# A change to a kernel

A Trainium2 kernel in Tile. Each change is traced through the code before it is run; then its result is given, and at the end why.

## The inputs

From the reference program:

~~~python
D_MODEL = 1024
BATCH = 1
SEQ = 256
DEPTH = 2
GRID_W = 64
CTX_LEN = 256
EPS = 1e-6
N_HEADS = 8
Q_LORA = 384
KV_LORA = 256
QK_NOPE = 64
QK_ROPE = 32
V_HEAD = 64
ROPE_BASE = 10000.0
Q_BLOCK = 128
ATTN_SCALE = (QK_NOPE + QK_ROPE) ** -0.5
HY_WIDTH = 512
HY_EMB = 17
HY_FILTER_HIDDEN = 64
HY_DECAY_MIN = -math.log(1e-2) / 1.5
HY_DECAY_MAX = -math.log(1e-2) / 0.3
D_FF = 2816
N_EXPERTS = 8
TOP_K = 2
N_DENSE = (DEPTH + 1) // 2
N_MOE = DEPTH // 2
KV_START = Q_LORA
HY_START = KV_START + KV_LORA + QK_ROPE
GATE_START = HY_START + 3 * HY_WIDTH
IN_COLS = GATE_START + 2 * D_MODEL
kernel_name = 'hybrid_mla_hyena_moe_dit_trunk'
~~~

The reference program's inputs, by name, type and shape:

~~~text
x: float32 [1, 256, 1024]
c: float32 [1, 1024]
ctx: float32 [1, 256, 1024]
c_ctx: float32 [1024]
w_mod: float32 [2, 1024, 6144]
b_mod: float32 [2, 6144]
norm1_g: float32 [2, 1024]
norm2_g: float32 [2, 1024]
w_in: float32 [2, 1024, 4256]
q_norm_g: float32 [2, 384]
kv_norm_g: float32 [2, 256]
w_uq: float32 [2, 384, 768]
w_uk: float32 [2, 256, 512]
w_uv: float32 [2, 256, 512]
hy_short_w: float32 [2, 3, 1536]
hy_short_b: float32 [2, 1536]
hy_w1: float32 [2, 17, 64]
hy_b1: float32 [2, 64]
hy_w2: float32 [2, 64, 64]
hy_b2: float32 [2, 64]
hy_w3: float32 [2, 64, 1024]
hy_freq: float32 [2, 64]
hy_decay: float32 [2, 2, 512]
hy_bias: float32 [2, 512]
w_br_attn: float32 [2, 512, 1024]
w_br_hy: float32 [2, 512, 1024]
w_out: float32 [2, 1024, 1024]
ffn_w_gate: float32 [1, 1024, 2816]
ffn_w_up: float32 [1, 1024, 2816]
ffn_w_down: float32 [1, 2816, 1024]
moe_router: float32 [1, 1024, 8]
moe_w_gate: float32 [1, 8, 1024, 2816]
moe_w_up: float32 [1, 8, 1024, 2816]
moe_w_down: float32 [1, 8, 2816, 1024]
final_g: float32 [1024]
~~~

## The kernel

This version passes the check below. Parts that the changes do not touch are left out, as marked.

~~~python
import math
from contextlib import ExitStack
import numpy as np
import concourse.bass as bass
import concourse.tile as tile
from concourse import mybir
F32 = mybir.dt.float32
F32R = mybir.dt.float32r
I32 = mybir.dt.int32
AF = mybir.ActivationFunctionType
OP = mybir.AluOpType
AX = mybir.AxisListType.X
D = 1024
DFF = 2816
NE = 8
EPS = 1e-6
SCALE = 96 ** -0.5
KV0, HY0, GT0 = 384, 672, 2208
# ... lines 19 to 21 left out
C2 = float(np.float32(np.int64((TWO_PI - C1) * 2 ** 21) / 2.0 ** 21))
# ... lines 23 to 30 stand in the diff
    w = (2 * np.arange(n, dtype=np.float64)[None, :] + 1) * math.pi / 512.0
# ... lines 32 to 35 left out
    col = np.tile(np.arange(64, dtype=np.float32), 4)
# ... lines 37 to 39 left out
    ss = np.concatenate([-sin, sin], 1)
# ... lines 41 to 45 left out
    tt = np.linspace(0.0, 1.0, n, dtype=f32)[:, None]
# ... lines 47 to 57 left out
    def __init__(self, nc, specs, raws, outs, look):
        self.nc, self.specs, self.raws, self.outs, self.look = nc, specs, raws, outs, look
        self.made, self.used, self.ready = 0, 0, {}
# ... lines 61 to 63 left out
        key, n, loads, parts = self.specs[i]
        raw = self.raws()
        for lo, hi, src, shape in loads:
# ... lines 67 to 80 left out
    def take(self, key, held=0):
        i = self.used
        self.used += 1
        assert self.specs[i][0] == key, (self.specs[i][0], key)
        while self.made < len(self.specs) and self.made <= i + self.look - held:
            self.make()
        return self.ready.pop(i)
def trunk(ctx, tc, T, out, dump=None, stop=None):
    nc = tc.nc
    dump = dump or (lambda *a: None)
    consts = ctx.enter_context(tc.tile_pool(name="consts", bufs=1))
    slots = ctx.enter_context(tc.tile_pool(name="slots", bufs=1))
    small = ctx.enter_context(tc.tile_pool(name="small", bufs=1))
# ... lines 94 to 100 left out
    banks, held = list(range(8)), set()
    def PS(hold=None):
        k = next(b for b in banks if b not in held)
        banks.remove(k)
        banks.append(k)
        if hold is not None:
            held.add(k)
            hold.append(k)
        return psum.tile([128, 512], F32, name=nm("ps"), tag=f"bank{k}")
    def release(hold):
        held.difference_update(hold)
        hold.clear()
    free = list(range(N_SLOT))
    class Slot:
        def __init__(self, k, t):
            self.k, self.t = k, t
    def slot(dtype, shape=None, name="s"):
        k = free.pop(0)
        t = slots.tile([128] + list(shape or [2048]), dtype, name=nm(name), tag=f"slot{k}")
        return Slot(k, t)
    def drop(*ss):
        for s in ss:
            free.append(s.k)
    def tmp(tag, shape, dtype=F32, bufs=2):
        return small.tile([128] + list(shape), dtype, name=nm(tag), tag=tag, bufs=bufs)
    def f(ap):
        return ap.bitcast(F32)
    def mm(o, l, r, a, b):
        pe.matmul(o, l, r, start=a, stop=b)
    def mm3(o, lh, ll, rh, rl, a, b):
        pe.matmul(o, lh, rh, start=a, stop=False)
        pe.matmul(o, lh, rl, start=False, stop=False)
        pe.matmul(o, ll, rh, start=False, stop=b)
# ... lines 134 to 138 left out
    def split(h, l, src):
        act.activation(h, src, AF.Copy)
        dve.tensor_tensor(l, src, f(h), OP.subtract)
    def row_bcast(t, off, n):
        return bass.AP(tensor=t.tensor, offset=t.offset + off, ap=[[0, 128], [1, n]])
    def wap(w, r0, nk, c0, ncol):
        return w[r0:r0 + nk * 128, c0:c0 + ncol].rearrange("(k p) c -> p k c", p=128)
    misc = consts.tile([128, 274], F32, name="misc")
    act.dma_start(out=misc, in_=T["k_misc"][:, 0:274])
    ident, krope = misc[:, 0:128], misc[:, 128:256].rearrange("p (a b) -> p a b", a=2)
# ... lines 149 to 151 left out
    ones_r = consts.tile([128, 128], F32R, name="ones_r")
    dve.tensor_copy(ones_r, ones)
# ... lines 154 to 160 stand in the diff
        cond = tmp("t2", [512], bufs=3)
        nc.sync.dma_start(out=cond[0:8, 0:128], in_=T["c"].rearrange("a (k p) -> (a k) p", p=128))
        nc.sync.dma_start(out=cond[8:16, 0:128], in_=T["c_ctx"].rearrange("(k p) -> k p", p=128))
        act.activation(cond[0:16, 128:256], cond[0:16, 0:128], AF.Silu)
# ... lines 165 to 194 stand in the diff
    def raw_next():
        ri[0] += 1
# ... lines 197 to 201 left out
    def qk_parts(h, raw, l):
        res = []
# ... lines 204 to 209 left out
        res.append((h[:, 768:1024], raw[:, 576:832], l[:, 768:1024]))
        return res
# ... lines 212 to 221 stand in the diff
            specs.append((("qk", l, p), 1024,
                          [(0, 576, wap(T["w_uq"][l], 0, 3, p * 192, 192), 3),
                           (576, 832, wap(T["w_uk"][l], 0, 2, p * 128, 128), 2)], qk_parts))
# ... lines 225 to 239 stand in the diff
                specs.append(((n, l, j), 1024, [(0, 1024, wap(w, 0, 8, c0 + j * 128, 128), 8)], None))
            specs.append((("br", l, j), 1024,
                          [(0, 512, wap(T["w_br_attn"][l], 0, 4, j * 128, 128), 4),
                           (512, 1024, wap(T["w_br_hy"][l], 0, 4, j * 128, 128), 4)], None))
        for cb in range(4):
# ... lines 245 to 255 left out
    ws = Stream(nc, specs, raw_next, hl_next, 2)
    def mod_first(between):
        hold = []
# ... lines 259 to 262 left out
        for kc in range(8):
# ... lines 264 to 277 left out
        p3 = p2.rearrange("p (j r) -> p j r", j=4)
# ... lines 279 to 285 left out
    def mod_task(l, kind, ncond, finish):
        acc = []
        def step(kc):
# ... lines 289 to 292 left out
            for c in range(ncond):
# ... lines 294 to 296 left out
                else:
                    dve.scalar_tensor_tensor(a, raw, condT[:, kc, c:c + 1], a, OP.mult, OP.add)
        steps = [lambda kc=kc: step(kc) for kc in range(8)]
# ... lines 300 to 305 stand in the diff
            p = PS()
            for c in range(ncond):
                for j in range(8):
                    mm(p[:, c * 8 + j:c * 8 + j + 1], acc.t[:, c, j * 128:(j + 1) * 128], ones[:, 0:1], True, True)
            for c in range(ncond):
                dve.tensor_tensor(dst(c), p[:, c * 8:c * 8 + 8], vcol(l, V_BM + kind * 8, 8), OP.add)
        return go
    bc = {}
    def fin_bcast(l, kind, ncond, key, half=0):
        def go(acc):
            if key not in bc:
                bc[key] = slot(F32, [2, 1024], "bc")
            s = bc[key]
# ... lines 319 to 326 stand in the diff
                    mm(p, ones_r, sp.t[:, 0, cc], True, False)
                    mm(p, ones_r, sp.t[:, 1, cc], False, True)
                    dve.tensor_tensor(d[:, cc], p, d[:, cc], OP.add)
                drop(sp)
# ... lines 331 to 339 stand in the diff
        ksh, ksc, vrow = (0, 1, V_N1) if which == 1 else (3, 4, V_N2)
        sh, sc = mod_cols(l, ksh, ncond), mod_cols(l, ksc, ncond)
# ... lines 342 to 347 left out
        bg.extend(mod_task(l, ksc, ncond, fin))
    def rstd_of(ss, n, width):
# ... lines 350 to 367 stand in the diff
            for j in range(2):
# ... lines 369 to 374 left out
        def keep(self):
            ps = [self.transpose(q) for q in range(4)]
            self.nT = slot(F32, [8, 256], "nT")
            for q in range(4):
# ... lines 379 to 404 stand in the diff
        raw = slot(F32, [2, 512], "dft")
# ... lines 406 to 410 left out
    def filter_steps(l, state, q):
        P = {}
        def s0():
# ... lines 414 to 421 left out
            P["dec"] = dec
# ... lines 423 to 429 stand in the diff
            dve.tensor_scalar(k, x, 1.0 / TWO_PI, MAGIC, OP.mult, OP.add)
            dve.tensor_scalar(k, k, MAGIC, None, OP.subtract)
# ... lines 432 to 495 left out
    class Pair:
        def __init__(self, n, name):
            if n == 512:
                self.s = [slot(F32R, [4, 512], name) for _ in range(2)]
                self.h, self.l = self.s[0].t, self.s[1].t
# ... lines 501 to 526 stand in the diff
                act.activation(junk[:, :width], ps[tb][:, :width], AF.Square, accum_out=ss[:, tb:tb + 1])
            rstd_of(ss[:, 0:nb], nb, width)
            res = []
            for tb in range(nb):
# ... lines 531 to 536 stand in the diff
                p = PS()
                for tb in range(nb):
                    pe.transpose(p[:, tb * 128:(tb + 1) * 128], toks[tb][:, kc * 128:(kc + 1) * 128], ident)
                h, lo = dst(kc)
# ... lines 541 to 547 stand in the diff
            if tb < 2:
                t1 = tmp("kr", [2, 32], bufs=1)
                dve.tensor_tensor(t1[:, 0, :], src, krope[:, tb, 0:32], OP.mult)
                dve.tensor_tensor(t1[:, 1, 0:16], src[:, 16:32], krope[:, tb, 32:48], OP.mult)
                dve.tensor_tensor(t1[:, 1, 16:32], src[:, 0:16], krope[:, tb, 48:64], OP.mult)
                dve.tensor_tensor(krp[:, tb], t1[:, 0:1, :].to_broadcast([128, 4, 32]),
# ... lines 554 to 561 stand in the diff
        for tb in range(4):
            pe.transpose(p[:, tb * 128:(tb + 1) * 128], krp[:, tb].rearrange("p a b -> p (a b)"), ident)
# ... lines 564 to 570 stand in the diff
        else:
# ... lines 572 to 575 left out
        def proj_block(key, n):
            wh, wl = (t.rearrange("p (k c) -> p k c", k=8) for t in ws.take(key))
            p = PS()
            for kc in range(8):
                mm3(p[:, :n], wh[:, kc], wl[:, kc], H(kc)[:, :n], L(kc)[:, :n], kc == 0, kc == 7)
            return p
# ... lines 582 to 601 left out
        def next_unit():
# ... lines 603 to 608 stand in the diff
        wh, wl = (t.rearrange("p (k c) -> p k c", k=2) for t in ws.take(("uv", l)))
# ... lines 610 to 690 left out
            ptc = [x[:, 3, :].rearrange("p (k q) -> p k q", k=2) for x in (cq.h, cq.l)]
# ... lines 692 to 698 stand in the diff
                proj_pair(h // 2 + 1)
# ... lines 700 to 706 stand in the diff
        if l == 0:
            drop(qtab)
# ... lines 709 to 719 left out
        for s in range(NS):
            yh, yl = slot(F32R, [2, 2, 512], "Yh"), slot(F32R, [2, 2, 512], "Yl")
            Y.append((yh, yl))
            for kb in range(2):
# ... lines 724 to 731 left out
                for cs, op in ((0, OP.subtract), (1, OP.add)):
                    t1, t2 = tmp("u", [512], bufs=2), tmp("t2", [512], bufs=3)
                    dve.tensor_tensor(t1, zs[0], K.t[:, cs, kb, :], OP.mult)
                    dve.tensor_tensor(t2, zs[1], K.t[:, 1 - cs, kb, :], OP.mult)
                    dve.tensor_tensor(t1, t1, t2, op)
# ... lines 737 to 742 stand in the diff
# ... lines 743 to 755 left out
        drop(Gd, z, x0[0], *[a for y in Y for a in y])
# ... lines 757 to 768 stand in the diff
# ... lines 769 to 778 left out
        nb = 4 if l == 0 else 2
        def piece(cb, i, held=0):
            return [t.rearrange("p (k c) -> p k c", k=4) for t in ws.take(("out", l, cb, i), held)]
        def mms(p, tb, i, w):
            t = slice(tb * 128, (tb + 1) * 128)
            for kk in range(4):
                kc = i * 4 + kk
                mm3(p[:, 0:256], MH(kc)[:, t], ML(kc)[:, t], w[0][:, kk], w[1][:, kk], kc == 0, kc == 7)
        def finish(tb, cb, p):
            c = slice(cb * 256, (cb + 1) * 256)
            add_res(res(tb)[:, c], p[:, 0:256], g(tb)[:, c])
            done(tb, cb)
        for cb in range(3):
# ... lines 792 to 799 left out
        for tb in range(nb):
# ... lines 801 to 804 left out
    def add_res(x, p, g):
        t = tmp("t2", [512], bufs=3)
# ... lines 807 to 814 stand in the diff
    def load_tok(name, q):
        s = slot(F32, [2, 1024], name)
        src = T[name][0] if len(T[name].shape) == 3 else T[name]
        q.dma_start(out=s.t, in_=src.rearrange("(b p) d -> p b d", p=128))
        return s
# ... lines 820 to 873 stand in the diff
    dump("ctx1_0", cs_)
# ... lines 875 to 889 stand in the diff
            return [t.rearrange("p (k c) -> p k c", k=8) for t in ws.take((n, j), held)]
        def mms(p, w, cols):
            for kc in range(8):
                mm3(p[:, cols], w[0][:, kc], w[1][:, kc], H(kc)[:, cols], L(kc)[:, cols], kc == 0, kc == 7)
        ps = [PS(), PS()]
# ... lines 895 to 904 left out
        t = tmp("P", [512], bufs=6)
# ... lines 906 to 912 stand in the diff
    fst = {}
    fsteps = filter_steps(1, fst, pool)
    asplit = [0]
    def next_a():
        i = asplit[0]
        asplit[0] += 1
        if i < 44:
            j, sp = i % 22, sps[i // 2 % 2].t[:, i % 2]
# ... lines 921 to 965 stand in the diff
    pool.dma_start(out=gg.t[:, 0, :], in_=row_bcast(T["final_g"], 0, D))
    dump("x1_1", xs)
# ... lines 968 to 1011 stand in the diff
        dve.tensor_tensor(eq, eq, rev3, OP.mult)
        dve.reduce_max(r, eq, axis=AX)
# ... lines 1014 to 1029 stand in the diff
    mm(p[:, 8:16], ones, mask[:, 0, :], False, True)
# ... lines 1031 to 1041 stand in the diff
    xT = [slot(F32R, [8, 256], "xT") for _ in range(2)]
# ... lines 1043 to 1069 stand in the diff
            return aT1.t[:, 0, fc - 16, :], aT1.t[:, 1, fc - 16, :]
# ... lines 1071 to 1074 left out
        sel, PTs, wslot = {}, {}, {}
# ... lines 1076 to 1082 left out
        def gather(pr):
# ... lines 1084 to 1097 left out
            pt_t = tmp("P", [2, 256], F32R, bufs=6)
            p = PS()
            for e in range(2):
# ... lines 1101 to 1113 stand in the diff
                pend.pop(0)()
        def scatter(e):
            pr, ei = divmod(e, 2)
            PT = PTs[pr]
            def go():
# ... lines 1119 to 1126 left out
        def act_T(fb, a):
            def go():
                p = PS()
                for j in range(2):
                    pe.transpose(p[:, j * 128:(j + 1) * 128], a[:, j * 128:(j + 1) * 128], ident)
                h, lo = AT2(fb)
                split(h, lo, p[:, 0:256].rearrange("p (j s) -> p j s", j=2))
# ... lines 1134 to 1139 stand in the diff
                select(pr + 1)
            for fb in range(11):
                p = PS()
                for i, n in enumerate(("gate", "up")):
                    wh, wl = (t.rearrange("p (k c) -> p k c", k=8) for t in wm.take((n, e, fb)))
                    for kc in range(8):
# ... lines 1146 to 1151 stand in the diff
                pend.append(act_T(fb, a))
            hold = []
            py = [PS(hold), PS(hold)]
            for fb in range(11):
                wh, wl = (t.rearrange("p (k c) -> p k c", k=2) for t in wm.take(("down", e, fb)))
# ... lines 1157 to 1165 left out
            for hh in range(2):
                c = slice(hh * 512, (hh + 1) * 512)
                act.activation(yh.t[:, 0, c], py[hh], AF.Copy, scale=wsl)
                dve.scalar_tensor_tensor(yh.t[:, 1, c], py[hh], wsl, f(yh.t[:, 0, c]), OP.mult, OP.subtract)
# ... lines 1170 to 1188 stand in the diff
       "moe_w_down", "final_g"]
def kernel(**inputs):
# ... lines 1191 to 1193 left out
    arrays, T = {}, {}
    for name, a in [(n, np.ascontiguousarray(inputs[n])) for n in INS] + list(shape_constants().items()):
        arrays[f"in_{name}_dram"] = a
        T[name] = nc.dram_tensor(f"in_{name}_dram", a.shape, mybir.dt.from_np(a.dtype), kind="ExternalInput").ap()
# ... lines 1198 to 1203 left out
~~~

## The check

Each version is built for the chip and then run in the instruction-level simulator with its race detector on. The run must end, and the outputs must be finite and agree with the reference within bounds. A version can fail by a data race, a semaphore race, a deadlock, NaN or inf, wrong values, a read of memory that it has not written, or a refusal by the build. The simulator fills memory that was never written with NaN and refuses most reads of bytes that still belong to an earlier tile. Tile gives a tile its slot at its first write; tiles of one tag take their slots in the order in which the code first writes them, while other ready work may be reordered; a deadlock over slots is found when the kernel is built.

## Change 1, to the kernel above

~~~diff
--- before.py
+++ after.py
@@ -23,8 +23,7 @@
 C3 = TWO_PI - C1 - C2
 PI_LO = 3.1415925
 N_SLOT = 17
-V_N1, V_N2, V_QN, V_KN, V_SW, V_SB, V_HB, V_BM, V_F1, V_F2, V_FR, V_ROWS = \
-    0, 8, 16, 19, 21, 57, 69, 73, 121, 122, 123, 124
+V_N1, V_N2, V_QN, V_KN, V_SB, V_HB, V_F1, V_F2, V_FR, V_SW, V_BM, V_COLS = 0, 8, 16, 19, 21, 33, 37, 38, 39, 40, 76, 124
 def shape_constants():
     n = 256
     t = np.arange(n, dtype=np.float64)[:, None]
@@ -154,7 +153,7 @@
     mhalf = consts.tile([128, 4], F32, name="mhalf")
     dve.memset(mhalf, -0.5)
     condT = consts.tile([128, 8, 2], F32, name="condT")
-    vecs = [consts.tile([128, 128], F32, name=f"vec{l}") for l in range(2)]
+    vecs = consts.tile([128, 2, V_COLS], F32, name="vecs")
     modA = {}
     invS = [consts.tile([128, 4], F32, name=f"invS{l}") for l in range(2)]
     def setup_vectors():
@@ -165,30 +164,38 @@
         p = PS()
         pe.transpose(p[:, 0:16], cond[0:16, 128:256], ident[0:16, 0:16])
         dve.tensor_copy(condT.rearrange("p k c -> p c k"), p[:, 0:16].rearrange("p (c k) -> p c k", c=2))
-    def setup_rows(l, q):
-        rows = tmp("t2", [512], bufs=3)
-        dve.memset(rows[:, 0:128], 0.0)
-        r = rows[:, 0:128]
-        def row(a, src):
-            v = src.rearrange("(k p) -> k p", p=128)
-            q.dma_start(out=r[a:a + v.shape[0]], in_=v)
-        row(V_N1, T["norm1_g"][l])
-        row(V_N2, T["norm2_g"][l])
-        row(V_QN, T["q_norm_g"][l])
-        row(V_KN, T["kv_norm_g"][l])
-        row(V_SW, T["hy_short_w"][l].rearrange("a b -> (a b)"))
-        row(V_SB, T["hy_short_b"][l])
-        row(V_HB, T["hy_bias"][l])
-        row(V_BM, T["b_mod"][l])
-        for a, n in ((V_F1, "hy_b1"), (V_F2, "hy_b2"), (V_FR, "hy_freq")):
-            q.dma_start(out=r[a:a + 1, 0:64], in_=T[n][l:l + 1, :])
+    def setup_rows(q):
+        parts = [[(V_N1, "norm1_g", 8), (V_N2, "norm2_g", 8), (V_QN, "q_norm_g", 3), (V_KN, "kv_norm_g", 2),
+                  (V_SB, "hy_short_b", 12), (V_HB, "hy_bias", 4), (V_F1, "hy_b1", 1), (V_F2, "hy_b2", 1), (V_FR, "hy_freq", 1)],
+                 [(V_SW, "hy_short_w", 36)], [(V_BM, "b_mod", 48)]]
+        loaded = []
+        for part in reversed(parts):
+            rows = tmp("P", [512], bufs=6)
+            if len(part) > 1:
+                dve.memset(rows[:, 0:128], 0.0)
+            n = sum(k for _, _, k in part)
+            a = 0
+            for _, name, k in part:
+                src = T[name]
+                if len(src.shape) == 3:
+                    src = src.rearrange("l a b -> l (a b)")
+                if k == 1:
+                    q.dma_start(out=rows[a:a + 2, 0:64], in_=src)
+                else:
+                    q.dma_start(out=rows[a:a + 2 * k, 0:128], in_=src.rearrange("l (k p) -> (l k) p", p=128))
+                a += 2 * k
+            loaded.append((part, rows, a))
         def fin():
-            p = PS()
-            pe.transpose(p[:, 0:128], r, ident)
-            dve.tensor_copy(vecs[l], p[:, 0:128])
+            for part, rows, n in loaded:
+                p = PS()
+                pe.transpose(p[:, 0:n], rows[0:n, 0:128], ident[0:n, 0:n])
+                a = 0
+                for col, _, k in part:
+                    dve.tensor_copy(vecs[:, :, col:col + k], p[:, a:a + 2 * k].rearrange("p (l k) -> p l k", l=2))
+                    a += 2 * k
         return fin
     def vcol(l, a, n=1):
-        return vecs[l][:, a:a + n]
+        return vecs[:, l, a:a + n]
     raw_t = consts.tile([128, 4, 1024], F32, name="raw")
     hl_t = [consts.tile([128, 2, 1024], F32R, name=f"hl{i}") for i in range(3)]
     ri, hi_i = [0], [0]
@@ -212,10 +219,9 @@
     specs = []
     for l in range(2):
         w = T["w_in"][l]
-        for i in range(4):
-            specs.append((("kv", l, i), 576, [(0, 576, wap(w, i * 256, 2, KV0, 288), 2)], None))
-        for i in range(4):
-            specs.append((("q", l, i), 768, [(0, 768, wap(w, i * 256, 2, 0, 384), 2)], None))
+        for name, c0, n in (("kv", KV0, 288), ("q", 0, 384))[::1 - 2 * l]:
+            for i in range(4):
+                specs.append(((name, l, i), 2 * n, [(0, 2 * n, wap(w, i * 256, 2, c0, n), 2)], None))
         def hy(c):
             specs.append((("hy", l, c), 1024, [(0, 1024, wap(w, 0, 8, HY0 + c * 128, 128), 8)], None))
         def qk(p):
@@ -225,15 +231,16 @@
         hy(0)
         specs.append((("uv", l), 1024, [(0, 1024, wap(T["w_uv"][l], 0, 2, 0, 512), 2)], None))
         qk(0)
-        hy(4)
+        for c in (4, 1):
+            hy(c)
         qk(1)
-        for c in (1, 5):
+        for c in (5, 2):
             hy(c)
         qk(2)
-        for c in (2, 6):
+        for c in (6, 3):
             hy(c)
         qk(3)
-        for c in (3, 7, 8, 9, 10, 11):
+        for c in (7, 8, 9, 10, 11):
             hy(c)
         for j in range(8):
             for n, c0 in (("ga", GT0), ("gh", GT0 + D)):
@@ -300,6 +307,7 @@
         def last():
             finish(acc[0])
             drop(acc[0])
+        last.defer = True
         return steps + [last]
     def fin_feature(l, kind, ncond, dst):
         def go(acc):
@@ -319,8 +327,14 @@
             for c in range(ncond):
                 d = s.t[:, c + half, :]
                 pool.dma_start(out=d, in_=row_bcast(T["b_mod"], l * 6 * D + kind * D, D))
-                sp = slot(F32R, [2, 1024], "bsp")
-                split(sp.t[:, 0], sp.t[:, 1], acc.t[:, c, :])
+            sps = [slot(F32R, [2, 1024], "bsp") for c in range(ncond)]
+            for c in range(ncond):
+                split(sps[c].t[:, 0], sps[c].t[:, 1], acc.t[:, c, :])
+            bg.insert(0, lambda: end(s, sps))
+            bg[0].defer = True
+        def end(s, sps):
+            for c, sp in enumerate(sps):
+                d = s.t[:, c + half, :]
                 for hh in range(2):
                     p = PS()
                     cc = slice(hh * 512, (hh + 1) * 512)
@@ -331,9 +345,12 @@
         return go
     bg = []
     def run_bg(n=1):
-        for _ in range(n):
-            if bg:
+        for i in range(n):
+            if bg and not (i and getattr(bg[0], "defer", False)):
                 bg.pop(0)()
+    def flush_bg():
+        while bg:
+            bg.pop(0)()
     def mod_cols(l, kind, ncond):
         return [consts.tile([128, 8], F32, name=f"mod{kind}_{l}_{c}") for c in range(ncond)]
     def queue_norm_mods(l, which, ncond):
@@ -350,18 +367,24 @@
         dve.tensor_scalar(ss, ss, 1.0 / width, EPS, OP.mult, OP.add)
         pool.tensor_tensor(ss, ss, mhalf[:, 0:n], OP.pow)
     class Norm:
-        def __init__(self, src, b0):
-            self.src, self.c0 = src, b0 * 128
-            self.xn = slot(F32, [2, 1024], "xn")
+        def __init__(self, src, b0, parts):
+            self.src, self.c0, self.parts = src, b0 * 128, parts
+            self.sq = tmp("sq", [2, 4], bufs=3)
             self.ss = tmp("ss", [4], bufs=4)
-            self.nT = None
-        def squares(self):
-            for i in range(2):
-                act.activation(self.xn.t[:, i, :], self.src[:, i, :], AF.Square, accum_out=self.ss[:, i:i + 1])
-        def scale(self):
-            rstd_of(self.ss[:, 0:2], 2, D)
-            for i in range(2):
-                dve.tensor_scalar(self.xn.t[:, i, :], self.src[:, i, :], self.ss[:, i:i + 1], None, OP.mult)
+            self.xn = self.nT = None
+        def squares(self, i, k):
+            n = D // self.parts
+            junk = tmp("P", [512], bufs=6)
+            act.activation(junk[:, :n], self.src[:, i, k * n:(k + 1) * n], AF.Square, accum_out=self.sq[:, i, k:k + 1])
+        def rstd(self, i):
+            v = self.ss[:, i:i + 1]
+            dve.tensor_reduce(v, self.sq[:, i, 0:self.parts], axis=AX, op=OP.add)
+            rstd_of(v, 1, D)
+        def scale(self, i):
+            if self.xn is None:
+                self.xn = slot(F32, [2, 1024], "xn")
+            self.rstd(i)
+            dve.tensor_scalar(self.xn.t[:, i, :], self.src[:, i, :], self.ss[:, i:i + 1], None, OP.mult)
         def transpose(self, q):
             p = PS()
             p3 = p.rearrange("p (j t) -> p j t", j=2)
@@ -379,26 +402,23 @@
                 copy(q, self.nT.t[:, 2 * q:2 * q + 2, :], ps[q])
         def evac(self, q, src, ab, hTh, hTl):
             A, B = ab
+            t, los = tmp("t2", [2, 256], bufs=3), []
             for j in range(2):
                 kc = q * 2 + j
                 h = hTh[kc // 4].t[:, kc % 4, self.c0:self.c0 + 256]
                 lo = hTl[kc // 4].t[:, kc % 4, self.c0:self.c0 + 256]
                 a1, b1 = A[:, kc:kc + 1], B[:, kc:kc + 1]
                 act.activation(h, src[:, j, :], AF.Identity, bias=b1, scale=a1)
-                t = tmp("t2", [512], bufs=3)
-                dve.tensor_scalar(t[:, 0:256], src[:, j, :], a1, b1, OP.mult, OP.add)
-                dve.tensor_tensor(lo, t[:, 0:256], f(h), OP.subtract)
+                dve.tensor_scalar(t[:, j, :], src[:, j, :], a1, b1, OP.mult, OP.add)
+                los.append((lo, t[:, j, :], f(h)))
+            for lo, tj, h in los:
+                dve.tensor_tensor(lo, tj, h, OP.subtract)
         def finish(self, ab, hTh, hTl, between=None):
-            if self.nT is not None:
-                for q in range(4):
-                    self.evac(q, self.nT.t[:, 2 * q:2 * q + 2, :], ab, hTh, hTl)
-                drop(self.nT)
-                return
             ps = [self.transpose(q) for q in range(4)]
             for q in range(4):
                 self.evac(q, ps[q], ab, hTh, hTl)
-                if between and q == 1:
-                    between()
+                if between and q < 2:
+                    between(q)
     def hT_views(hTh, hTl):
         return (lambda kc: hTh[kc // 4].t[:, kc % 4, :]), (lambda kc: hTl[kc // 4].t[:, kc % 4, :])
     def load_dft(name, q=pool):
@@ -423,7 +443,7 @@
             q.dma_start(out=dec.t[:, 0, :], in_=row_bcast(T["hy_decay"], l * 1024, 1024))
             P["F"] = load_dft("k_fwd", q)
         def sine(p, b, o):
-            v = vecs[l][0:64]
+            v = vecs[0:64, l]
             x, k = tmp("t2", [512], bufs=3), tmp("t2", [512], bufs=3)
             x, k = x[0:64, 0:256], k[0:64, 0:256]
             dve.tensor_scalar(x, p[0:64, 0:256], v[:, b:b + 1], v[:, V_FR:V_FR + 1], OP.add, OP.mult)
@@ -501,26 +521,28 @@
             else:
                 self.s = [slot(F32R, [2, 4, 256], name)]
                 self.h, self.l = self.s[0].t[:, 0], self.s[0].t[:, 1]
-    def mixer(l, hTh, hTl, K, hooks):
+    def mixer(l, hTh, hTl, state, hooks, fsteps):
         N = 512 if l == 0 else 256
         NS = N // 256
         H, L = hT_views(hTh, hTl)
         qtab = slot(F32, [4, 512], "qtab")
         pool.dma_start(out=qtab.t[:, 0:2], in_=T["k_qrope"])
         def inproj(name, width, nb):
-            ps = {}
+            ps, hold = {}, []
             for i in range(4):
                 wh, wl = ws.take((name, l, i))
                 wh, wl = (t.rearrange("p (k c) -> p k c", k=2) for t in (wh, wl))
                 for tb in range(nb):
                     if i == 0:
-                        ps[tb] = PS()
+                        ps[tb] = PS(hold)
                     for kk in range(2):
                         kc = i * 2 + kk
                         mm3(ps[tb][:, :width], H(kc)[:, tb * 128:(tb + 1) * 128], L(kc)[:, tb * 128:(tb + 1) * 128],
                             wh[:, kk], wl[:, kk], kc == 0, kc == 7)
-            return ps
-        def norm_cols(ps, nb, width):
+                if i % 2 and fsteps:
+                    fsteps.pop(0)()
+            return ps, hold
+        def norm_cols(ps, hold, nb, width):
             ss = tmp("ss", [4], bufs=4)
             for tb in range(nb):
                 junk = tmp("t2", [512], bufs=3)
@@ -531,6 +553,7 @@
                 t = tmp("P", [512], bufs=6)
                 dve.tensor_scalar(t[:, :width], ps[tb][:, :width], ss[:, tb:tb + 1], None, OP.mult)
                 res.append(t)
+            release(hold)
             return res
         def to_T(toks, nb, nk, gain, dst):
             for kc in range(nk):
@@ -541,7 +564,10 @@
                 g = vcol(l, gain + kc)
                 act.activation(h, p[:, :nb * 128], AF.Copy, scale=g)
                 dve.scalar_tensor_tensor(lo, p[:, :nb * 128], g, f(h), OP.mult, OP.subtract)
-        kv_ps = inproj("kv", 288, 4)
+        cq_tok = None
+        if l == 1:
+            cq_tok = norm_cols(*inproj("q", 384, 2), 2, 384)
+        kv_ps, kv_hold = inproj("kv", 288, 4)
         krp = tmp("t2", [4, 4, 32], bufs=3)
         for tb in range(4):
             src = kv_ps[tb][:, 256:288]
@@ -554,8 +580,9 @@
                                   t1[:, 1:2, :].to_broadcast([128, 4, 32]), OP.add)
             else:
                 dve.tensor_copy(krp[:, tb], src.unsqueeze(1).to_broadcast([128, 4, 32]))
-        ckv_tok = norm_cols(kv_ps, 4, 256)
-        q_ps = inproj("q", 384, N // 128)
+        ckv_tok = norm_cols(kv_ps, kv_hold, 4, 256)
+        if l == 0:
+            q_ps, q_hold = inproj("q", 384, 4)
         ckv = slot(F32R, [2, 2, 512], "ckv")
         kt = slot(F32R, [2, 2, 512], "kt")
         p = PS()
@@ -564,7 +591,8 @@
         for e, r in ((0, slice(64, 128)), (1, slice(0, 64))):
             split(kt.t[r, e, 0, :], kt.t[r, e, 1, :], p[r, :])
         to_T(ckv_tok, 4, 2, V_KN, lambda kc: (ckv.t[:, 0, kc, :], ckv.t[:, 1, kc, :]))
-        cq_tok = norm_cols(q_ps, N // 128, 384)
+        if l == 0:
+            cq_tok = norm_cols(q_ps, q_hold, 4, 384)
         if l == 0:
             z = slot(F32, [4, 512], "z")
             zv = z.t
@@ -603,6 +631,9 @@
             if units:
                 unit(units.pop(0))
         next_unit()
+        while fsteps:
+            fsteps.pop(0)()
+        K = state["K"]
         cq = Pair(N, "cq")
         to_T(cq_tok, N // 128, 3, V_QN, lambda kc: (cq.h[:, kc, :], cq.l[:, kc, :]))
         vt = [slot(F32R, [4, 512], "vt") for _ in range(2)]
@@ -692,7 +723,9 @@
         proj_pair(0)
         next_unit()
         scores(0)
+        next_unit()
         for h in range(8):
+            probs_T(h)
             if h < 7:
                 scores(h + 1)
             if h % 2 == 0 and h < 6:
@@ -700,7 +733,6 @@
                 if h == 4:
                     drop(ckv)
                     x0.append(slot(F32, [4, 512], "x0"))
-            probs_T(h)
             next_unit()
             values(h)
         drop(kt, qt, pt, *cq.s, *vt)
@@ -737,6 +769,15 @@
                     split(yh.t[:, cs, kb, :], yl.t[:, cs, kb, :], t1)
             next_unit()
         drop(Fd, K, *zt)
+        def gates(j):
+            res = []
+            for n in ("ga", "gh"):
+                p = proj_block((n, l, j), N)
+                g = tmp("P", [512], bufs=6)
+                act.activation(g[:, :N], p[:, :N], AF.Sigmoid)
+                res.append(g)
+            return res
+        gate = [gates(0)]
         oh = Pair(N, "oh")
         for j in range(4):
             p = PS()
@@ -757,12 +798,7 @@
         dump(f"oh{l}", oh)
         mT = [Pair(N, "mT") for _ in range(2)]
         for j in range(8):
-            pa = proj_block(("ga", l, j), N)
-            ga = tmp("P", [512], bufs=6)
-            act.activation(ga[:, :N], pa[:, :N], AF.Sigmoid)
-            pb = proj_block(("gh", l, j), N)
-            gh = tmp("P", [512], bufs=6)
-            act.activation(gh[:, :N], pb[:, :N], AF.Sigmoid)
+            ga, gh = gate.pop(0) if gate else gates(j)
             wh, wl = (t.rearrange("p (b k c) -> p b k c", b=2, k=4) for t in ws.take(("br", l, j)))
             for b, src, g in ((0, oT, ga), (1, oh, gh)):
                 p = PS()
@@ -807,8 +843,8 @@
         n = p.shape[1]
         dve.tensor_tensor(t[:, :n], p, g, OP.mult)
         dve.tensor_tensor(x, x, t[:, :n], OP.add)
+    rows0 = setup_rows(pool)
     setup_vectors()
-    rows0 = setup_rows(0, act)
     pads.extend(consts.tile([128, 2, 258], F32, name=f"pad{i}") for i in range(2))
     for t in pads:
         dve.memset(t[:, :, 0:258:257], 0.0)
@@ -820,54 +856,48 @@
     def alloc_hT():
         return [slot(F32R, [4, 512], "hTh") for _ in range(2)], [slot(F32R, [4, 512], "hTl") for _ in range(2)]
     fst = {}
-    fsteps = filter_steps(0, fst, act)
-    xs, cs_ = load_tok("x", nc.sync), load_tok("ctx", nc.sync)
-    fsteps.pop(0)()
-    rows0()
-    norms = [Norm(xs.t, 0), Norm(cs_.t, 2)]
+    fsteps = filter_steps(0, fst, pool)
+    toks, norms = [], []
     def between(kc):
-        if kc == 0:
-            for n in norms:
-                n.squares()
-            for n in norms:
-                n.scale()
-        elif kc in (1, 2):
-            norms[kc - 1].keep()
-        elif fsteps:
+        if kc < 2:
+            toks.append(load_tok(("x", "ctx")[kc], nc.sync))
+            norms.append(Norm(toks[kc].t, 2 * kc, 2))
+        elif kc < 4:
+            n = norms[kc - 2]
+            for i in range(2):
+                for k in range(2):
+                    n.squares(i, k)
+            for i in range(2):
+                n.scale(i)
+        elif kc < 6:
+            norms[kc - 4].keep()
+        elif kc == 6:
+            rows0()
             fsteps.pop(0)()
     mod_first(between)
     hTh, hTl = alloc_hT()
     for q in range(4):
         for n, c in zip(norms, range(2)):
             n.evac(q, n.nT.t[:, 2 * q:2 * q + 2, :], modA[1, 0, c], hTh, hTl)
-    drop(xs, cs_, norms[0].nT, norms[1].nT)
-    while fsteps:
-        fsteps.pop(0)()
+        if q < 3:
+            ws.make()
+    drop(*toks, norms[0].nT, norms[1].nT)
     dump("hT0", (hTh, hTl))
     if stop == "hT0":
         return
-    bg.append(setup_rows(1, pool))
     bg.extend(mod_task(0, 2, 2, fin_bcast(0, 2, 2, "g1")))
     queue_norm_mods(0, 2, 2)
-    MH, ML, mT = mixer(0, hTh, hTl, fst["K"], lambda j: run_bg(4))
-    run_bg(99)
+    MH, ML, mT = mixer(0, hTh, hTl, fst, lambda j: run_bg(4), fsteps)
+    flush_bg()
     xs, cs_ = load_tok("x", pool), load_tok("ctx", pool)
     g1 = bc.pop("g1")
     streams = (xs, cs_)
-    class Tail:
-        def __init__(self, ns):
-            self.norms = [Norm(streams[i].t, 2 * i) for i in range(ns)]
-        def done(self, tb):
-            n = self.norms[tb // 2]
-            act.activation(n.xn.t[:, tb % 2, :], n.src[:, tb % 2, :], AF.Square, accum_out=n.ss[:, tb % 2:tb % 2 + 1])
-            if tb % 2 == 1 and tb // 2 == 0:
-                n.scale()
-    tail = []
+    norms = [Norm(xs.t, 0, 4), Norm(cs_.t, 2, 4)]
     def done0(tb, cb):
-        if cb == 3:
-            if tb == 0:
-                tail.append(Tail(2))
-            tail[0].done(tb)
+        n = norms[tb // 2]
+        n.squares(tb % 2, cb)
+        if cb == 3 and tb < 2:
+            n.scale(tb)
     out_proj(0, MH, ML, lambda b: streams[b // 2].t[:, b % 2, :], lambda b: g1.t[:, b // 2, :], done0)
     drop(g1, *mT[0].s, *mT[1].s)
     dump("x1_0", xs)
@@ -875,15 +905,21 @@
     if stop == "x1_0":
         return
     hTh, hTl = alloc_hT()
-    nl, ncx = tail.pop().norms
+    nl, ncx = norms
     nl.finish(modA[2, 0, 0], hTh, hTl, ncx.scale)
     H, L = hT_views(hTh, hTl)
     bg.extend(mod_task(0, 5, 2, fin_bcast(0, 5, 2, "g2")))
     queue_norm_mods(1, 1, 2)
     bg.extend(mod_task(1, 2, 1, fin_bcast(1, 2, 1, "g", 0)))
     bg.extend(mod_task(1, 5, 1, fin_bcast(1, 5, 1, "g", 1)))
-    bg.extend(mod_task(1, 3, 1, fin_bcast(1, 3, 1, "n", 0)))
-    bg.extend(mod_task(1, 4, 1, fin_bcast(1, 4, 1, "n", 1)))
+    n2 = {k: mod_cols(1, k, 1)[0] for k in (3, 4)}
+    def fin_both(kind):
+        def go(acc):
+            fin_feature(1, kind, 1, lambda c: n2[kind])(acc)
+            fin_bcast(1, kind, 1, "n", kind - 3)(acc)
+        return go
+    for k in (3, 4):
+        bg.extend(mod_task(1, k, 1, fin_both(k)))
     asl = [slot(F32, [4, 512], "a") for _ in range(6)]
     for j in range(22):
         def piece(n, held=0):
@@ -906,7 +942,7 @@
         act.activation(t, ps[0], AF.Silu)
         dve.tensor_tensor(asl[j // 4].t[:, j % 4, :], t, ps[1], OP.mult)
         run_bg(3)
-    run_bg(99)
+    flush_bg()
     drop(*hTh, *hTl)
     g2 = bc.pop("g2")
     sps = [slot(F32R, [2, 2, 512], "asp") for _ in range(2)]
@@ -921,45 +957,127 @@
             split(sp[:, 0], sp[:, 1], asl[j // 4].t[:, j % 4, :])
     next_a()
     next_a()
+    norms = [Norm(xs.t, 0, 2), Norm(cs_.t, 2, 2)]
     for hh in range(2):
         hold = []
         ps = [PS(hold) for _ in range(4)]
-        for j in range(11):
-            wh, wl = (t.rearrange("p (k c) -> p k c", k=2) for t in ws.take(("down", hh, j)))
+        def piece(j, held=0):
+            w = [t.rearrange("p (k c) -> p k c", k=2) for t in ws.take(("down", hh, j), held)]
             next_a()
             next_a()
+            return w
+        def mms(j, w, tb):
+            t = slice(tb * 128, (tb + 1) * 128)
             for kk in range(2):
                 sp = sps[(j + hh) % 2].t[:, kk]
-                for tb in range(4):
-                    mm3(ps[tb], sp[:, 0, tb * 128:(tb + 1) * 128], sp[:, 1, tb * 128:(tb + 1) * 128],
-                        wh[:, kk], wl[:, kk], j == 0 and kk == 0, j == 10 and kk == 1)
+                mm3(ps[tb], sp[:, 0, t], sp[:, 1, t], w[0][:, kk], w[1][:, kk], j == 0 and kk == 0, j == 10 and kk == 1)
+        def finish(tb):
+            c = slice(hh * 512, (hh + 1) * 512)
+            add_res(streams[tb // 2].t[:, tb % 2, c], ps[tb], g2.t[:, tb // 2, c])
+            norms[tb // 2].squares(tb % 2, hh)
+            if hh == 1 and tb < 2:
+                norms[0].scale(tb)
+        for j in range(11 - 2 * hh):
+            w = piece(j)
+            for tb in range(4):
+                mms(j, w, tb)
             if hh == 1:
                 if j % 2 == 0 and j:
                     drop(asl[j // 2 - 1])
-                if j in (0, 2, 4, 6, 8, 9):
+                if j in (0, 2, 4, 6, 8):
                     fsteps.pop(0)()
-        c = slice(hh * 512, (hh + 1) * 512)
         if hh == 1:
-            drop(*asl[5:], *sps)
-            tail.append(Tail(2))
+            w = [piece(9), piece(10, 1)]
+            drop(*asl[4:])
         for tb in range(4):
-            add_res(streams[tb // 2].t[:, tb % 2, c], ps[tb], g2.t[:, tb // 2, c])
             if hh == 1:
-                tail[0].done(tb)
+                for j in (9, 10):
+                    mms(j, w[j - 9], tb)
+            finish(tb)
         release(hold)
-    drop(g2)
+    drop(g2, *sps)
+    fsteps.pop(0)()
     dump("x2_0", xs)
     dump("ctx2_0", cs_)
     if stop == "x2_0":
         return
     hTh, hTl = alloc_hT()
-    nl, ncx = tail.pop().norms
+    nl, ncx = norms
     nl.finish(modA[1, 1, 0], hTh, hTl, ncx.scale)
     ncx.finish(modA[1, 1, 1], hTh, hTl)
     drop(cs_)
-    MH, ML, mT = mixer(1, hTh, hTl, fst["K"], lambda j: None)
     gg, nn = bc["g"], bc["n"]
-    out_proj(1, MH, ML, lambda b: xs.t[:, b, :], lambda b: gg.t[:, 0, :], lambda tb, cb: None)
+    rt = consts.tile([128, 2, 8, 8], F32, name="rt")
+    brow = consts.tile([128, 8], F32, name="brow")
+    def route_prep(j):
+        if j == 0:
+            pool.dma_start(out=rt[:, 0], in_=T["moe_router"][0].rearrange("(k p) e -> p k e", p=128))
+            gn = slot(F32, [2048], "gn")
+            pool.dma_start(out=gn.t[:, 0:D], in_=row_bcast(T["norm2_g"], D, D))
+            dve.scalar_tensor_tensor(nn.t[:, 1, :], nn.t[:, 1, :], 1.0, gn.t[:, 0:D], OP.add, OP.mult)
+            drop(gn)
+            dve.scalar_tensor_tensor(n2[4], n2[4], 1.0, vcol(1, V_N2, 8), OP.add, OP.mult)
+            dve.tensor_tensor(rt[:, 1], rt[:, 0], n2[4].unsqueeze(2).to_broadcast([128, 8, 8]), OP.mult)
+        if j == 4:
+            p = PS()
+            for kc in range(8):
+                mm(p[:, 0:8], n2[3][:, kc:kc + 1].to_broadcast([128, 128]), rt[:, 0, kc, :], kc == 0, kc == 7)
+            dve.tensor_copy(brow, p[:, 0:8])
+    MH, ML, mT = mixer(1, hTh, hTl, fst, route_prep, [])
+    extra = [slot(F32, [2048], "rawx").t for _ in range(2)]
+    hls = [slot(F32R, [2048], "hlx").t for _ in range(5)] + [t.rearrange("p a b -> p (a b)") for t in hl_t]
+    raws = extra + [raw_t[:, 0:2].rearrange("p a b -> p (a b)"), raw_t[:, 2:4].rearrange("p a b -> p (a b)")]
+    def moe_stream():
+        res = []
+        for e in range(NE):
+            for fb in range(11):
+                for n in ("gate", "up"):
+                    res.append(((n, e, fb), 2048, [(0, 2048, wap(T["moe_w_" + n][0][e], 0, 8, fb * 256, 256), 8)], None))
+            for fb in range(11):
+                res.append((("down", e, fb), 2048, [(0, 2048, wap(T["moe_w_down"][0][e], fb * 256, 2, 0, 1024), 2)], None))
+        ri, hi_i = [0], [0]
+        def rnext():
+            ri[0] += 1
+            return raws[(ri[0] - 1) % len(raws)]
+        def hnext(n):
+            hi_i[0] += 2
+            return hls[(hi_i[0] - 2) % len(hls)], hls[(hi_i[0] - 1) % len(hls)]
+        return Stream(nc, res, rnext, hnext, len(hls) // 2 - 1)
+    wm = moe_stream()
+    wm.make()
+    wm.make()
+    xA = slot(F32, [2, 1024], "xA")
+    xTr = slot(F32, [8, 256], "xTr")
+    nrm = Norm(xs.t, 0, 4)
+    hold = []
+    lgp = [PS(hold), PS(hold)]
+    later = []
+    route = consts.tile([128, 10, 16], F32, name="route")
+    lg, eq, oh1, oh2, lg2, comb, mask, rank, rank2, tt = (route[:, i, :].rearrange("p (b e) -> p b e", b=2) for i in range(10))
+    def logits(tb, cb):
+        p = PS()
+        for j in range(2):
+            kc = cb * 2 + j
+            pe.transpose(p[:, j * 128:(j + 1) * 128], xs.t[:, tb, kc * 128:(kc + 1) * 128], ident)
+        v = xTr.t[:, cb * 2:cb * 2 + 2, tb * 128:(tb + 1) * 128]
+        act.activation(v, p[:, 0:256].rearrange("p (j t) -> p j t", j=2), AF.Copy)
+        later.append(lambda: logits2(tb, cb, v))
+    def logits2(tb, cb, v):
+        for j in range(2):
+            kc = cb * 2 + j
+            mm(lgp[tb][:, 0:8], v[:, j, :], rt[:, 1, kc, :], kc == 0, kc == 7)
+    def done1(tb, cb):
+        for fn in [later.pop(0) for _ in range(len(later))]:
+            fn()
+        c = slice(cb * 256, (cb + 1) * 256)
+        nrm.squares(tb, cb)
+        dve.tensor_tensor(xA.t[:, tb, c], xs.t[:, tb, c], nn.t[:, 1, c], OP.mult)
+        later.append(lambda: logits(tb, cb))
+        if cb == 3:
+            nrm.rstd(tb)
+    out_proj(1, MH, ML, lambda b: xs.t[:, b, :], lambda b: gg.t[:, 0, :], done1)
+    while later:
+        later.pop(0)()
     drop(*mT[0].s, *mT[1].s)
     upper, iota = pads[0][:, 0, 0:128], pads[0][:, 0, 128:256]
     pool.dma_start(out=pads[0][:, 0, 0:256], in_=T["k_misc"][:, 274:530])
@@ -968,44 +1086,20 @@
     if stop == "x1_1":
         return
     h2 = [slot(F32R, [2, 1024], "h2") for _ in range(2)]
-    A, B = nn.t[:, 1, :], nn.t[:, 0, :]
     h2r = slot(F32, [2, 1024], "h2r")
-    gn = slot(F32, [2, 1024], "gn")
-    rt = slot(F32, [8, 8], "rt")
-    pool.dma_start(out=rt.t, in_=T["moe_router"][0].rearrange("(k p) e -> p k e", p=128))
-    pool.dma_start(out=gn.t[:, 0, :], in_=row_bcast(T["norm2_g"], D, D))
-    dve.scalar_tensor_tensor(A, A, 1.0, gn.t[:, 0, :], OP.add, OP.mult)
-    ss = tmp("ss", [4], bufs=4)
-    for i in range(2):
-        act.activation(h2r.t[:, i, :], xs.t[:, i, :], AF.Square, accum_out=ss[:, i:i + 1])
-    rstd_of(ss[:, 0:2], 2, D)
     for i in range(2):
         v = h2r.t[:, i, :]
-        dve.scalar_tensor_tensor(v, xs.t[:, i, :], ss[:, i:i + 1], A, OP.mult, OP.mult)
-        dve.tensor_tensor(v, v, B, OP.add)
-        split(h2[0].t[:, i, :], h2[1].t[:, i, :], v)
-    drop(nn, gn)
-    h2T = slot(F32, [8, 256], "h2T")
-    for q in range(4):
-        p = PS()
-        p3 = p.rearrange("p (j t) -> p j t", j=2)
-        for j in range(2):
-            for i in range(2):
-                pe.transpose(p3[:, j, i * 128:(i + 1) * 128], h2r.t[:, i, (q * 2 + j) * 128:(q * 2 + j + 1) * 128], ident)
-        act.activation(h2T.t[:, q * 2:q * 2 + 2, :], p3, AF.Copy)
-    p = PS()
-    for i in range(2):
-        for kc in range(8):
-            mm(p[:, i * 8:i * 8 + 8], h2T.t[:, kc, i * 128:(i + 1) * 128], rt.t[:, kc, :], kc == 0, kc == 7)
-    drop(h2T, h2r, rt)
-    route = consts.tile([128, 12, 16], F32, name="route")
-    lg, eq, oh1, oh2, lg2, comb, mask, rank, rank2, tt = (route[:, i, :].rearrange("p (b e) -> p b e", b=2) for i in range(10))
+        dve.scalar_tensor_tensor(v, xA.t[:, i, :], nrm.ss[:, i:i + 1], nn.t[:, 0, :], OP.mult, OP.add)
+        act.activation(h2[0].t[:, i, :], v, AF.Copy)
+        pool.tensor_tensor(h2[1].t[:, i, :], v, f(h2[0].t[:, i, :]), OP.subtract)
+        dve.scalar_tensor_tensor(lg[:, i, :], lgp[i][:, 0:8], nrm.ss[:, i:i + 1], brow, OP.mult, OP.add)
+    release(hold)
+    drop(xA, xTr, nn, h2r)
     sm = consts.tile([128, 8, 2], F32, name="sm")
     m1, r1, m2, r2, dd, w1, w2 = (sm[:, i, :] for i in range(7))
     rev3 = rev.rearrange("p (b e) -> p b e", b=2)
     def b8(v):
         return v.unsqueeze(2).to_broadcast([128, 2, 8])
-    dve.tensor_copy(lg, p[:, 0:16].rearrange("p (b e) -> p b e", b=2))
     for src, m, r, o in ((lg, m1, r1, oh1), (lg2, m2, r2, oh2)):
         dve.reduce_max(m, src, axis=AX)
         dve.tensor_tensor(eq, src, b8(m), OP.is_equal)
@@ -1014,16 +1108,7 @@
         dve.tensor_tensor(o, rev3, b8(r), OP.is_equal)
         if src is lg:
             dve.scalar_tensor_tensor(lg2, oh1, -3e38, lg, OP.mult, OP.add)
-    dve.tensor_tensor(dd, m2, m1, OP.subtract)
-    act.activation(dd, dd, AF.Exp)
-    dve.tensor_scalar(w1, dd, 1.0, None, OP.add)
-    dve.reciprocal(w1, w1)
-    dve.tensor_tensor(w2, dd, w1, OP.mult)
     dve.tensor_tensor(mask, oh1, oh2, OP.add)
-    dve.tensor_tensor(comb, oh1, b8(w1), OP.mult)
-    dve.tensor_tensor(tt, oh2, b8(w2), OP.mult)
-    dve.tensor_tensor(comb, comb, tt, OP.add)
-    dump("comb", comb)
     p = PS()
     mm(p[:, 0:8], upper, mask[:, 0, :], True, True)
     mm(p[:, 8:16], upper, mask[:, 1, :], True, False)
@@ -1031,11 +1116,20 @@
     mm(p[:, 16:24], ones, mask[:, 0, :], True, False)
     mm(p[:, 16:24], ones, mask[:, 1, :], False, True)
     dve.tensor_copy(rank, p[:, 0:16].rearrange("p (b e) -> p b e", b=2))
-    dve.tensor_scalar(rank2, rank, 128.0, None, OP.subtract)
     mx = consts.tile([128, 1], F32, name="mx")
+    dve.reduce_max(mx, p[:, 16:24], axis=AX)
     cnt = consts.tile([128, 1], I32, name="cnt")
-    dve.reduce_max(mx, p[:, 16:24], axis=AX)
-    dve.tensor_copy(cnt, mx)
+    def weights():
+        dve.tensor_copy(cnt, mx)
+        dve.tensor_scalar(rank2, rank, 128.0, None, OP.subtract)
+        dve.tensor_tensor(dd, m2, m1, OP.subtract)
+        act.activation(dd, dd, AF.Exp)
+        dve.tensor_scalar(w1, dd, 1.0, None, OP.add)
+        dve.reciprocal(w1, w1)
+        dve.tensor_tensor(w2, dd, w1, OP.mult)
+        dve.tensor_tensor(comb, oh1, b8(w1), OP.mult)
+        dve.tensor_tensor(tt, oh2, b8(w2), OP.mult)
+        dve.tensor_tensor(comb, comb, tt, OP.add)
     dump("rank", rank)
     if stop == "rank":
         return
@@ -1043,27 +1137,7 @@
     aT0 = [slot(F32R, [16, 128], "aT") for _ in range(2)]
     aT1 = slot(F32R, [2, 6, 128], "aT1")
     yh = slot(F32R, [2, 1024], "yh")
-    extra = [slot(F32, [2048], "rawx") for _ in range(2)]
-    hls = [t.rearrange("p a b -> p (a b)") for t in hl_t] + [slot(F32R, [2048], "hlx").t for _ in range(5)]
-    raws = [raw_t[:, 0:2].rearrange("p a b -> p (a b)"), raw_t[:, 2:4].rearrange("p a b -> p (a b)")] + [e.t for e in extra]
-    def moe_specs():
-        res = []
-        for e in range(NE):
-            for fb in range(11):
-                for n in ("gate", "up"):
-                    res.append(((n, e, fb), 2048, [(0, 2048, wap(T["moe_w_" + n][0][e], 0, 8, fb * 256, 256), 8)], None))
-            for fb in range(11):
-                res.append((("down", e, fb), 2048, [(0, 2048, wap(T["moe_w_down"][0][e], fb * 256, 2, 0, 1024), 2)], None))
-        return res
-    def moe_pass(rk):
-        ri, hi_i = [0], [0]
-        def rnext():
-            ri[0] += 1
-            return raws[(ri[0] - 1) % len(raws)]
-        def hnext(n):
-            hi_i[0] += 2
-            return hls[(hi_i[0] - 2) % 8], hls[(hi_i[0] - 1) % 8]
-        wm = Stream(nc, moe_specs(), rnext, hnext, 3)
+    def moe_pass(rk, wm, after_gather=None):
         def AT(fc):
             if fc < 16:
                 return aT0[0].t[:, fc, :], aT0[1].t[:, fc, :]
@@ -1101,13 +1175,16 @@
                 for b in range(2):
                     pe.transpose(p[:, e * 256 + b * 128:e * 256 + (b + 1) * 128], f(t[:, b, e, :]), ident)
             act.activation(pt_t, p.rearrange("p (e s) -> p e s", e=2), AF.Copy)
+            PTs[pr] = pt_t
+        def slot_weights(pr):
+            t = sel[pr]
             p = PS()
             ws_t = tmp("wsl", [2], bufs=2)
             for e in range(2):
                 for b in range(2):
                     mm(p[:, e:e + 1], f(t[:, b, e, :]), comb[:, b, pr * 2 + e:pr * 2 + e + 1], b == 0, b == 1)
             dve.tensor_copy(ws_t, p[:, 0:2])
-            PTs[pr], wslot[pr] = pt_t, ws_t
+            wslot[pr] = ws_t
         pend = []
         def flush():
             while pend:
@@ -1134,6 +1211,8 @@
             return go
         select(0)
         gather(0)
+        if after_gather:
+            after_gather()
         for e in range(NE):
             pr, ei = divmod(e, 2)
             if ei == 1 and pr < 3:
@@ -1146,6 +1225,8 @@
                         s = slice(ei * 128, (ei + 1) * 128)
                         mm3(p[:, i * 256:(i + 1) * 256], xT[0].t[:, kc, s], xT[1].t[:, kc, s], wh[:, kc], wl[:, kc], kc == 0, kc == 7)
                 flush()
+                if fb == 3 and ei == 0:
+                    slot_weights(pr)
                 t, a = tmp("u", [512], bufs=2), tmp("t2", [512], bufs=3)
                 act.activation(t[:, 0:256], p[:, 0:256], AF.Silu)
                 dve.tensor_tensor(a[:, 0:256], t[:, 0:256], p[:, 256:512], OP.mult)
@@ -1170,19 +1251,22 @@
             release(hold)
             pend.append(scatter(e))
         flush()
-    moe_pass(rank)
+    moe_pass(rank, wm, weights)
     big = nc.values_load(cnt[0:1, 0:1], min_val=0, max_val=256)
     with tc.If(big > 128):
-        moe_pass(rank2)
+        moe_pass(rank2, moe_stream())
     drop(*xT, *aT0, aT1, yh, *h2)
     fo = slot(F32, [2, 1024], "fo")
-    ss = tmp("ss", [4], bufs=4)
+    nrm = Norm(xs.t, 0, 2)
     for b in range(2):
-        act.activation(fo.t[:, b, :], xs.t[:, b, :], AF.Square, accum_out=ss[:, b:b + 1])
-    rstd_of(ss[:, 0:2], 2, D)
+        for k in range(2):
+            nrm.squares(b, k)
+        nrm.rstd(b)
     for b in range(2):
-        dve.scalar_tensor_tensor(fo.t[:, b, :], xs.t[:, b, :], ss[:, b:b + 1], gg.t[:, 0, :], OP.mult, OP.mult)
-        nc.sync.dma_start(out=out[0, b * 128:(b + 1) * 128, :], in_=fo.t[:, b, :])
+        for k in range(2):
+            c = slice(k * 512, (k + 1) * 512)
+            dve.scalar_tensor_tensor(fo.t[:, b, c], xs.t[:, b, c], nrm.ss[:, b:b + 1], gg.t[:, 0, c], OP.mult, OP.mult)
+            nc.sync.dma_start(out=out[0, b * 128:(b + 1) * 128, c], in_=fo.t[:, b, c])
 INS = ["x", "c", "ctx", "c_ctx", "w_mod", "b_mod", "norm1_g", "norm2_g", "w_in", "q_norm_g", "kv_norm_g", "w_uq", "w_uk",
        "w_uv", "hy_short_w", "hy_short_b", "hy_w1", "hy_b1", "hy_w2", "hy_b2", "hy_w3", "hy_freq", "hy_decay", "hy_bias",
        "w_br_attn", "w_br_hy", "w_out", "ffn_w_gate", "ffn_w_up", "ffn_w_down", "moe_router", "moe_w_gate", "moe_w_up",
~~~

### Trace

1. Hunks in order.
 - V_* constants: one `vecs` [128,2,124] replaces two [128,128] tiles.
 - `setup_rows(q)`: three "P" tiles, one batched load for both layers.
 - specs: kv/q order for l=1, hy order.
 - `last.defer`, `fin_bcast` split into `go` and `end`, `flush_bg`.
 - `Norm`: new tag "sq", junk in "P", lazy `xn` slot; `evac` takes one t2 tile.
 - `mixer`: held banks in `inproj`, filter steps inside it, q before kv for l=1, a unit moved, `probs_T` before `scores`, `gates(0)` early.
 - Start: loads, norms and rows inside `between`; `ws.make()` three times.
 - Down loop: last two pieces run per token block.
 - Router: `rt`, `brow`, `route_prep`, logits inside `out_proj`; MoE stream made early.
 - `moe_pass`: `slot_weights`, `weights`. The final norm in halves.

2. Vector columns. Widths are 8,8,3,2,12,4,1,1,1 from column 0, giving 0,8,16,19,21,33,37,38,39; then 36 from 40 and 48 from 76, ending at 124. This agrees with the constants. Rows per part: 2·40=80, 72, 96, all ≤128. The load is "(l k) p" and the copy reads "p (l k) -> p l k", so layers land correctly. The 64-wide rows are 2 rows each; columns 64..127 come from `dve.memset(rows[:, 0:128], 0.0)`. The other two parts fill all 128 columns of exactly the rows transposed (`rows[0:n, 0:128]`), so no unwritten byte is read. `vecs[0:64, l]` keeps `v[:, b:b+1]` valid.

3. Do three row tiles starve "P"? They live from `rows0 = setup_rows(pool)` to `between(6)`, while `squares` takes eight junk tiles at kc 2 and 3. Six buffers less three leaves three, and each junk tile dies at once. With strict rotation the fourth junk tile would wait on rows. The passing code answers that: `krp` (t2, bufs=3) stays live across four t2 junk tiles in `norm_cols(kv_ps, ...)`, which under rotation would meet the krp slot while krp's transpose bank waits on those same kv results. Slots therefore come from whichever are free. Closed.

4. Are `vecs` ready? `rows0()` runs at kc 6, just before the first filter step; the printed modulation reads by `vcol` are in finishes or evacuations afterward. The body of `mod_first` around kc is left out.

5. Weight order. Specs: hy0, uv, qk0, hy4, hy1, qk1, hy5, hy2, qk2, hy6, hy3, qk3, hy7, ... Uses: unit 0, uv, pair 0, unit 4, `scores(0)`, unit 1, then h=0: pair 1, unit 5; h=1: 2; h=2: pair 2, 6; h=3: 3; h=4: pair 3, 7; h=5: 8. They match. x0 is appended at h=4, before unit 8. `[::1 - 2 * l]` reverses only l=1, as does `if l == 1: cq_tok = ...`. `gates(0)` takes ga, gh ahead of br 0, as listed. The asserts in `take` hold.

6. Banks and "P" in the mixer. kv holds 4, released in `norm_cols` before q of l=0 holds 4; filter steps then have 4 free, the same as under the down loop's four holds. For l=1, two cq tiles plus four ckv tiles are exactly six in "P"; the kv `to_T` frees four before more are needed. Squares there use t2. This closes.

7. t2 for l=0: `krp` is live while q's filter steps run. `sine` uses two t2 tiles, x and k. A step needing three at once would deadlock; lines 432 to 495 are left out, so this stays a possible risk, not a finding. Steps: one at kc 6, two in kv, two in q, the rest in `while fsteps`, before `K = state["K"]`. For layer 1: five in the loop, one after; six as before.

8. Background. `go` inserts `end` at the front; `last` then drops acc. The next `run_bg` pops `end` at i=0, so the following task starts later. `flush_bg` empties all before `bc.pop`. Two `sps` slots: at a hook with hT 4, oT 2, oh 2, mT 4, plus acc, s, sps 2, the count is 16 of 17 slots. Fits.

9. Norm. parts=4: squares with cb 0..3 fill `sq[:, i, 0:4]`; `scale` runs at cb 3. parts=2 likewise with hh or k. `ncx.scale` is called as `between(q)` for q 0 and 1, hence both rows before `ncx.finish`. All "sq" bytes reduced have been written.

10. Down loop, hh=1. `next_a` is at 24 on entry; after piece 9 it is 44, and piece 10 adds no work. Piece 9 writes pair 21 to `sps[1]`, whose pair 19 was consumed at j=8. mms(9) reads `sps[0]` (pair 20), mms(10) `sps[1]` (pair 21). `piece(10, 1)` makes nothing beyond three stream entries. `drop(*asl[4:])` follows the last split. Each bank gets start at j=0, kk=0 and stop at j=10, kk=1. Correct.

11. Router algebra. logits = rstd·(x·A)R + B·R. `rt[:,1]` is R times (1+scale)·g from `n2[4]`; `brow` sums `n2[3]`·R through a broadcast stationary operand; step 0 in a later dim is an ordinary element step (the Trainium skill's SBUF page: later dims are element steps). `fin_both` writes n2 before `flush_bg` ends, before `route_prep`. The call site of hooks is left out; j 0 and 4 once each is what the code implies.

12. Logit groups. `lgp[0]` and `lgp[1]` are two held banks, so interleaved groups do not clear each other's bits; the PSUM page makes the bank × quadrant the zero region. Per tb the queue runs cb 0..3, with start at kc 0 and stop at kc 7; `while later` drains the tail. `lg` reads one PSUM input beside `brow` in SBUF. The new `pool.tensor_tensor` touches only SBUF: legal.

13. Slots at the router: xs, gg, nn, mT 2, extra 2, hls 5, xA, xTr = 14. Dropping mT gives 12, h2 and h2r make 15. Dropping four leaves 11, and xT 2, aT0 2, aT1, yh reach 17 = N_SLOT. The two early `wm.make()` use extra raw slots and hls 0..3, all fresh slots, not `hl_t`.

14. Space: vecs −32 B, route −128, rt +512, brow +32, n2 +64, sq +96, about 0.5 KiB net. The total cannot be formed from the printed lines; the risk is slight but real.

15. MoE. `weights` writes comb, rank2 and cnt after `gather(0)`; `slot_weights` first reads comb at e=0, fb 3, and yh uses `wslot` after fb 10. `sel[pr]` is last read at even e, before `select(pr + 1)` at odd e. `values_load(cnt)` comes later. The final halves cover all 1024 columns.

16. Weighing: no certain fault. The riskiest new access is the three "P" row tiles held across the squares, closed by step 3; next are unseen filter t2 use and the SBUF total. Forecast: the version passes.

Verdict before the run: it passes the check (chance of passing: 77 in 100).

### Result

The version passed the check.

## Why change 1 passed

A near version deadlocked:

~~~text
DeadlockException: Deadlock detected!
Tile t2_4_100 (needed by I-101, InstDMACopy from kernel.py::161) is waiting for a slot of tag 't2' of pool 'small' (bufs=3); all of that tag's slots are held by t2_1_85, t2_2_87, t2_3_89.
If the tiles on a line above must be live at the same time, raise bufs= for their tag or give some of them another tag.
  line 1283, in kernel: with tile.TileContext(nc) as tc:
~~~

From that version to this one (the hunks that bear on the fault; 9 others are left out):

~~~diff
--- before.py
+++ after.py
@@ -171,5 +171,5 @@
         loaded = []
         for part in reversed(parts):
-            rows = tmp("t2", [512], bufs=3)
+            rows = tmp("P", [512], bufs=6)
             if len(part) > 1:
                 dve.memset(rows[:, 0:128], 0.0)
~~~

The easiest place to break is `setup_rows(q)`. It now opens three row tiles at once, and `loaded` keeps them until `fin` transposes them at `kc == 6`. The line that keeps this right is `rows = tmp("P", [512], bufs=6)`.

The near version wrote `rows = tmp("t2", [512], bufs=3)`. Three tiles then fill that tag, and `rows0 = setup_rows(pool)` stands before `setup_vectors()`, whose first tile is `cond = tmp("t2", [512], bufs=3)`. The message fits exactly: t2_4_100 waits for its first DMA write while t2_1_85, t2_2_87 and t2_3_89 hold every slot. The rows are freed only by transposes written much later. Likely those stand behind work that needs `cond`; the message does not name that link. The rule comes from the message and the task's slot rule: live tiles of a tag must not exceed its `bufs`.

In "P", three rows leave three slots for the eight `junk` tiles, each dead after its activation, and t2 is empty for `cond`.

The old kernel was protected by calling `setup_vectors()` first and opening one row tile per layer.

The nine other hunks between the two versions are not printed, and what they change was not run in the near version, since its build stopped.

On a chip. No chip run of this version is shown, and a pass in the simulator leaves that open.

The trace in hindsight. Step 3 decided it: six "P" buffers less three rows leave three, for 2·2·2 = 8 short-lived squares. It did not name `cond`, the tile that starved in the near version, but the line it tested is the one that differs.



The recounts hold: 80, 72 and 96 rows; `next_a` 24 + 20 = 44; slots 14, 12, 15, 11, 17; net space 544 bytes, of which 96 are the "sq" tiles in pool `small`.

Step 3 inferred free-slot choice from the passing code. Steps 4, 5, 7, 8, 11 and 14 rested partly on left-out lines: the body of `mod_first`, the order of `units`, the filter steps, other live slots, the hook calls and the SBUF total. The pass settles those doubts for the build and the simulator only.

To carry over. When a setup helper is changed to keep several tiles of one tag until a later callback, count them against `bufs` together with every tile of that tag that must be live at the same time before the callback, including those in functions whose call order moved.
